# A change to a kernel

A Trainium2 kernel in Tile for eight cores. Each change is traced through the code before it is run; then its result is given, and at the end why.

## The inputs

From the reference program:

~~~python
D_MODEL = 2048
BATCH = 1
SEQ = 256
DEPTH = 1
DEC_BATCH = 1
DEC_SEQ = 256
PAST_LEN = 128
GRID_W = 64
NA_HEADS = 8
NA_HEAD_DIM = 128
NA_WIN_H = 8
NA_WIN_W = 16
MLA_HEADS = 8
Q_LORA = 512
KV_LORA = 512
NOPE_DIM = 128
ROPE_DIM = 64
V_DIM = 128
ROPE_BASE = 10000.0
Q_BLOCK = 128
N_EXPERTS = 16
EC_CAPACITY = 2
EXPERT_FF = 1024
EPS = 1e-6
NA_WIDTH = NA_HEADS * NA_HEAD_DIM
MLA_WIDTH = MLA_HEADS * V_DIM
MIX_WIDTH = NA_WIDTH + MLA_WIDTH
QK_DIM = NOPE_DIM + ROPE_DIM
P_TOTAL = 3 * NA_WIDTH + Q_LORA + KV_LORA + ROPE_DIM
SPLITS = (NA_WIDTH, 2 * NA_WIDTH, 3 * NA_WIDTH, 3 * NA_WIDTH + Q_LORA, 3 * NA_WIDTH + Q_LORA + KV_LORA)
kernel_name = 'hymba_na_mla_expert_choice_encoder'
_drawn_inputs = setup_float32
def setup_float32(seed: int = 0) -> dict:
    key = jax.random.key(0)
    ks = jax.random.split(key, 24)
    f32 = jnp.float32
    L = DEPTH
    def nrm(k, shape, fan_in):
        return jax.random.normal(k, shape, f32) * (fan_in ** -0.5)
    def gain(k, shape):
        return 1.0 + 0.05 * jax.random.normal(k, shape, f32)
    return {
        'x_prompt': jax.random.normal(ks[0], (BATCH, SEQ, D_MODEL), f32),
        'x_sample': jax.random.normal(ks[1], (DEC_BATCH, DEC_SEQ, D_MODEL), f32),
        'norm1_g': gain(ks[2], (L, D_MODEL)),
        'w_in': nrm(ks[3], (L, D_MODEL, P_TOTAL), D_MODEL),
        'na_q_norm': gain(ks[4], (L, NA_HEAD_DIM)),
        'na_k_norm': gain(ks[5], (L, NA_HEAD_DIM)),
        'na_rpb': 0.02 * jax.random.normal(ks[6], (L, NA_HEADS, 2 * NA_WIN_H - 1, 2 * NA_WIN_W - 1), f32),
        'q_a_norm': gain(ks[7], (L, Q_LORA)),
        'w_q_up': nrm(ks[8], (L, Q_LORA, MLA_HEADS * QK_DIM), Q_LORA),
        'kv_a_norm': gain(ks[9], (L, KV_LORA)),
        'w_kv_up': nrm(ks[10], (L, KV_LORA, MLA_HEADS * (NOPE_DIM + V_DIM)), KV_LORA),
        'mla_qn_norm': gain(ks[11], (L, NOPE_DIM)),
        'mla_qr_norm': gain(ks[12], (L, ROPE_DIM)),
        'mla_kn_norm': gain(ks[13], (L, NOPE_DIM)),
        'mla_kr_norm': gain(ks[14], (L, ROPE_DIM)),
        'na_out_norm': gain(ks[15], (L, NA_WIDTH)),
        'mla_out_norm': gain(ks[16], (L, MLA_WIDTH)),
        'w_out': nrm(ks[17], (L, MIX_WIDTH, D_MODEL), MIX_WIDTH),
        'norm2_g': gain(ks[18], (L, D_MODEL)),
        'w_router': nrm(ks[19], (L, D_MODEL, N_EXPERTS), D_MODEL),
        'w_gate': nrm(ks[20], (L, N_EXPERTS, D_MODEL, EXPERT_FF), D_MODEL),
        'w_up': nrm(ks[21], (L, N_EXPERTS, D_MODEL, EXPERT_FF), D_MODEL),
        'w_down': nrm(ks[22], (L, N_EXPERTS, EXPERT_FF, D_MODEL), EXPERT_FF),
    }
def setup_float32(seed=0):
    import zlib
    import numpy as np
    out = dict(_drawn_inputs(seed))
    spreads = {}
    factors = {'na_rpb': 3.702,
     'mla_qr_norm': 3.684,
     'mla_kr_norm': 3.103,
     'mla_qn_norm': 4.958,
     'mla_kn_norm': 4.629,
     'norm2_g': 2.785}
    for name, (base, spread) in spreads.items():
        noise = np.random.default_rng([zlib.crc32(name.encode()), seed]).standard_normal(out[name].shape)
        drawn = base * np.exp(spread * noise) if base else spread * noise
        out[name] = __import__('jax').numpy.asarray(drawn.astype(out[name].dtype))
    for name, factor in factors.items():
        out[name] = (out[name] * factor).astype(out[name].dtype)
    return out
def setup_inputs():
    return {k: jnp.asarray(v).astype(jnp.bfloat16) for k, v in setup_float32(0).items()}
~~~

## The kernel

This version passes the check below. Parts that the changes do not touch are left out, as marked.

~~~python
import numpy as np
from concourse.libnrt import PhysicalAddress, logical_to_physical_core_id
from concourse.kernels.custom_comms.operand import get_peer_info
from concourse import bass, mybir
CORES = ("core_a", "core_b", "hbm")
F32 = mybir.dt.float32
BF = mybir.dt.bfloat16
F16 = mybir.dt.float16
F32R = mybir.dt.float32r
ACT = mybir.ActivationFunctionType
ALU = mybir.AluOpType
AX = mybir.AxisListType
EPS = 1e-6
GROUPS = [list(range(8))]
KB = 1024
N_C = 15
CHUNK_AT = ([134 + 4 * i for i in range(N_C)] + [54 + 4 * i for i in range(7)] + [82 + 4 * i for i in range(9)]
            + [34, 38] + [42, 46, 50] + [0, 4, 8, 12])
def input_shard_spec():
    return {
        "na_rpb": (None, CORES, None, None),
        "q_a_norm": (None, ("core_b", "hbm")),
        "kv_a_norm": (None, ("core_b", "hbm")),
        "w_q_up": (None, None, CORES),
        "w_kv_up": (None, None, CORES),
        "na_out_norm": (None, CORES),
        "mla_out_norm": (None, CORES),
        "w_out": (None, None, CORES),
        "w_gate": (None, CORES, None, None),
        "w_up": (None, CORES, None, None),
        "w_down": (None, CORES, None, None),
    }
def _core(arm, logical):
    return PhysicalAddress.from_phys(logical_to_physical_core_id(logical, arm.node_id_4), node_id=arm.pa.node_id)
def _route(arm, src, dst):
    return get_peer_info(_core(arm, src), _core(arm, dst))
def _arrivals(arm, dst, srcs):
    base = arm.logical - arm.logical % 8
    return sum(bin(_route(arm, base + r, base + dst).peer_dma_mask).count("1") for r in srcs)
def _tables():
    i = np.arange(256)
    inv = (1.0 / (np.float32(10000.0) ** (np.arange(16, dtype=np.float32) / np.float32(16)))).astype(np.float32)
    ar = (i // 64).astype(np.float32)[:, None] * inv
    ac = (i % 64).astype(np.float32)[:, None] * inv
    tab = np.zeros((128, 256), np.float32)
    for d in range(64):
        a = ar if d < 32 else ac
        j = d % 16
        tab[d] = np.cos(a[:, j])
        tab[64 + d] = np.sin(a[:, j]) * (-1.0 if d % 32 < 16 else 1.0)
    eye = np.eye(128, dtype=np.float32)
    dup = (np.arange(128)[:, None] % 64 == np.arange(128)[None, :] % 64).astype(np.float32)
    rsum = (np.arange(128)[:, None] % 16 == np.arange(16)[None, :]).astype(np.float32)
    slot = (np.arange(128) % 32 + 1).astype(np.float32)[:, None]
    return tab, eye, dup, rsum, slot
def kernel(tc, ins, outs):
    nc = tc.nc
    pid = nc.partition_id()
    tab, eye, dup, rsum, slot = _tables()
    iota = np.tile(np.arange(1, 33, dtype=np.float32)[None], (128, 1))
# ... lines 61 to 75 left out
    with ExitStack() as ctx:
        sb = ctx.enter_context(tc.tile_pool(name="sb", bufs=1))
        ar = ctx.enter_context(tc.tile_pool(name="ar", bufs=1))
        wk = ctx.enter_context(tc.tile_pool(name="wk", bufs=3))
        def at(off, shape, dt, name, bufs=1):
            return ar.tile(shape, dt, name=name, tag=name, offset=int(off * KB), bufs=bufs)
        psp = ctx.enter_context(tc.tile_pool(name="ps", bufs=8, space=bass.MemoryType.PSUM))
        dr = ctx.enter_context(tc.tile_pool(name="dr", bufs=1, space=bass.MemoryType.DRAM))
        def ps(shape=(128, 512), dt=F32, name="ps"):
            return psp.tile(list(shape), dt, name=name, tag="ps")
        V, S, G, T = nc.vector, nc.scalar, nc.gpsimd, nc.tensor
        mm = T.matmul
        def rsq(out, in_, scale=1.0, bias=0.0):
            S.activation(out=out, in_=in_, func=ACT.Ln, scale=scale, bias=bias)
            S.activation(out=out, in_=out, func=ACT.Exp, scale=-0.5)
        S.preload_act_table_set("natural_log_exp_and_others")
        DEP = mybir.DependencyInfo(mybir.DependencyClass.Sync, mybir.DependencyReason.DATA)
        ORD = mybir.DependencyInfo(mybir.DependencyClass.NoSync, mybir.DependencyReason.DATA)
        pin = tc.keep_in_program_order
        win = ins["w_in"][0].rearrange("(k p) n -> p k n", p=128)
        wl = at(54, [128, 16, 128], BF, "wl")
        wpe = at(74, [128, 16, 64], BF, "wpe")
        wqkv = at(34, [128, 3, 16, 128], BF, "wqkv")
        x = at(178, [128, 4, 2048], BF, "x")
        eyef = sb.tile([128, 128], F32, name="eyef")
        gre = sb.tile([18, 128], BF, name="gre")
        grr = sb.tile([2, 128], BF, name="grr")
        grn = sb.tile([22, 128], BF, name="grn")
        S.dma_start(out=gre[0:16], in_=ins["norm1_g"][0].rearrange("(k p) -> k p", p=128))
        G.dma_start(out=eyef[:], in_=d_eye[:, :])
        nc.sync.dma_start(out=wl[:], in_=win[:, :, bass.ds(pid * 128 + 3072, 128)])
        S.dma_start(out=gre[16:17], in_=ins["q_a_norm"][0:1, :])
        S.dma_start(out=gre[17:18], in_=ins["kv_a_norm"][0:1, :])
        S.dma_start(out=grr[0:1, 0:64], in_=ins["mla_qr_norm"][0:1, :])
        S.dma_start(out=grr[1:2, 0:64], in_=ins["mla_kr_norm"][0:1, :])
        for s, k in enumerate(("x_prompt", "x_sample")):
            xv = ins[k][0].rearrange("(t p) d -> p t d", p=128)
            for t in range(2):
                nc.sync.dma_start(out=x[:, 2 * s + t], in_=xv[:, t])
        eyeb = sb.tile([128, 128], BF, name="eyeb")
        V.tensor_copy(out=eyeb[:], in_=eyef[:])
        eyeh = sb.tile([128, 128], F16, name="eyeh")
        V.tensor_copy(out=eyeh[:], in_=eyef[:])
        owt = sb.tile([128, 72], F32, name="owt")
        G.dma_start(out=owt[:], in_=d_own[bass.ds(pid * 128, 128), :])
        cstt = sb.tile([128, 435], F32, name="cstt")
        G.dma_start(out=cstt[:], in_=d_cst[:, :])
        rpbb = at(91.5, [64, 15, 31], BF, "rpbb")
        G.dma_start(out=rpbb[:], in_=ins["na_rpb"][0].rearrange("o a b -> o (a b)").to_broadcast([64, 465]).rearrange("o (a b) -> o a b", b=31))
        flg, tabo = owt[:, 0:1], owt[:, 1:65]
        esel = owt[0:48, 65:69].rearrange("p (s e) -> p s e", s=2)
        tabt, dupt, rsumt = cstt[:, 0:256], cstt[:, 256:384], cstt[:, 384:400]
        slott, iotat, half8t = cstt[:, 400:401], cstt[:, 401:433], cstt[0:8, 433:435]
        nc.sync.dma_start(out=wpe[:], in_=win[:, :, 4096:4160])
        for i in range(3):
            nc.sync.dma_start(out=wqkv[:, i], in_=win[:, :, bass.ds(pid * 128 + 1024 * i, 128)])
        for r, n in ((16, "na_q_norm"), (17, "na_k_norm"), (18, "mla_qn_norm"), (19, "mla_kn_norm"),
                     (20, "na_out_norm"), (21, "mla_out_norm")):
            G.dma_start(out=grn[r:r + 1], in_=ins[n][0:1, :])
        G.dma_start(out=grn[0:16], in_=ins["norm2_g"][0].rearrange("(k p) -> k p", p=128))
        rp = at(94.5, [64, 7, 128], BF, "rp")
        G.memset(rp[:], 0.0)
        G.tensor_copy(out=rp[:, :, 48:79], in_=rpbb[:, 4:11])
        dscr = dr.tile([64 * 896], BF, name="dscr")
        nc.sync.dma_start(out=dscr[:].rearrange("(a b) -> a b", a=64), in_=rp[:].rearrange("p a b -> p (a b)"))
        wq = at(82, [128, 4, 192], BF, "wq")
        nc.sync.dma_start(out=wq[:], in_=ins["w_q_up"][0].rearrange("(k p) n -> p k n", p=128))
        wkv = at(83.5, [128, 4, 256], BF, "wkv")
        nc.sync.dma_start(out=wkv[:], in_=ins["w_kv_up"][0].rearrange("(k p) n -> p k n", p=128))
        bias = at(90.5, [128, 2, 4, 64], BF, "bias")
        for rq in range(4):
            base = (3 - rq) * 128 + 63
            src = bass.AP(tensor=dscr[:].tensor, offset=dscr[:].offset + base, ap=[[895, 64], [128, 4], [1, 64]])
            nc.sync.dma_start(out=bias[(rq % 2) * 64:(rq % 2) * 64 + 64, rq // 2], in_=src)
        wo = at(46, [128, 16, 256], BF, "wo")
        wr = sb.tile([128, 2, 16], BF, name="wr")
        g2o = sb.tile([128, 2], BF, name="g2o")
        onesb = sb.tile([128, 128], BF, name="onesb")
        V.memset(onesb[:], 1.0)
        onesf = sb.tile([128, 128], F32, name="onesf")
        V.memset(onesf[:], 1.0)
        c8 = sb.tile([8, 128], F32, name="c8")
        V.memset(c8[:], 1.0 / 1024)
        wge = [ins["w_gate"][0, e].rearrange("(k p) f -> p k f", p=128) for e in range(2)]
        wue = [ins["w_up"][0, e].rearrange("(k p) f -> p k f", p=128) for e in range(2)]
        wde = [ins["w_down"][0, e].rearrange("(k p) f -> p k f", p=128) for e in range(2)]
        order = [(src[e][:, kq * 2:kq * 2 + 2]) for src in (wge, wue) for kq in range(8) for e in range(2)]
        order += [wde[e][:, kq:kq + 1] for kq in range(8) for e in range(2)]
        stream = []
        prev = []
        def push(count):
            for _ in range(count):
                n = len(stream)
                if n >= len(order):
                    return
                src = order[n]
                t = ar.tile([128, 2048], BF, name="wch", tag="wch%d" % n, offset=CHUNK_AT[n % len(CHUNK_AT)] * KB)
                i = nc.sync.dma_start(out=t[:].rearrange("p (k f) -> p k f", f=src.shape[2]), in_=src)
                depth = 3 if 5 <= n < 13 or n >= 30 else 2
                if len(prev) >= depth:
                    tc.add_manual_dep(i.ins, prev[-depth].ins.name, DEP, reason="pace")
                if prev:
                    tc.add_manual_dep(i.ins, prev[-1].ins.name, ORD, reason="order")
                prev.append(i)
                stream.append(t)
        gsw = grr[:, 64:128].rearrange("o (a b c) -> o a b c", a=2, b=2)
        gsr = grr[:, 0:64].rearrange("o (a b c) -> o a b c", a=2, b=2)
        g1c = sb.tile([128, 18], F32, name="g1c")
        g1b = g1c[:, 0:16].unsqueeze(2).to_broadcast([128, 16, 128])
        g1b6 = g1c[:, 0:16].unsqueeze(2).to_broadcast([128, 16, 64])
        lhi = wl
        llo = at(58, [128, 16, 128], BF, "llo")
        gl = sb.tile([128, 1], F32, name="gl")
        ssq = sb.tile([128, 4], F32, name="ssq")
        junk = at(70, [128, 2048], BF, "junk")
        xT = at(0, [128, 16, 512], BF, "xT")
        grc = sb.tile([128, 2], F32, name="grc")
        tk = sb.tile([128, 64], F32, name="tk")
# ... lines 194 to 198 left out
        def lf_mul(i):
            lfs[i] = at(118, [128, 4, 128], F32, "f5", 2)
            V.tensor_tensor(out=lfs[i][:], in0=wl[:, 4 * i:4 * i + 4], in1=g1b[:, 4 * i:4 * i + 4], op=ALU.mult)
            S.copy(out=lhi[:, 4 * i:4 * i + 4], in_=lfs[i][:])
        def lf_lo(i):
            V.tensor_tensor(out=llo[:, 4 * i:4 * i + 4], in0=lfs[i][:], in1=lhi[:, 4 * i:4 * i + 4], op=ALU.subtract)
        xps = {}
        def x_tr(t):
            for h in range(2):
                p = ps((128, 8, 128), BF)
                for kk in range(8):
                    T.transpose(p[:, kk], x[:, t, (h * 8 + kk) * 128:(h * 8 + kk + 1) * 128], eyeb[:])
                xps[t, h] = p
        def x_ev(t):
            S.copy(out=xT[:, 0:8, t * 128:(t + 1) * 128], in_=xps[t, 0][:])
            V.tensor_copy(out=xT[:, 8:16, t * 128:(t + 1) * 128], in_=xps[t, 1][:])
        def pf_mul(i):
            lfs[i] = at(118, [128, 8, 64], F32, "f5", 2)
            ks = slice(8 * i, 8 * i + 8)
            V.tensor_tensor(out=lfs[i][:], in0=wpe[:, ks], in1=g1b6[:, ks], op=ALU.mult)
            S.copy(out=phi[:, ks, 0:64], in_=lfs[i][:])
        def pf_lo(i):
            ks = slice(8 * i, 8 * i + 8)
            V.tensor_tensor(out=plo[:, ks, 0:64], in0=lfs[i][:], in1=phi[:, ks, 0:64], op=ALU.subtract)
        lat_ps = [ps((128, 256)) for _ in range(2)]
        def lat(s, hl):
            w = (lhi, llo)[hl]
            for k in range(16):
                mm(lat_ps[s][:], lhsT=w[:, k], rhs=xT[:, k, s * 256:(s + 1) * 256],
                   start=hl == 0 and k == 0, stop=hl == 1 and k == 15)
        def payload(s):
            a = slice(s * 256, (s + 1) * 256)
            b = slice(512 + s * 256, 512 + (s + 1) * 256)
            V.tensor_scalar(out=pay[:, a], in0=lat_ps[s][:], scalar1=gl[:], scalar2=None, op0=ALU.mult)
            V.scalar_tensor_tensor(out=pay[:, b], in0=lat_ps[s][:], scalar=gl[:], in1=pay[:, a], op0=ALU.mult, op1=ALU.subtract)
        E3 = {mybir.EngineType.PE, mybir.EngineType.DVE, mybir.EngineType.Activation}
        with tc.manual_schedule(engines=E3):
            p = ps((128, 18), BF)
            T.transpose(p[:], gre[:], eyeb[:18, :18])
            V.tensor_copy(out=g1c[:], in_=p[:])
            lf_mul(0)
# ... lines 240 to 275 left out
            xTo = at(76, [128, 16, 64], BF, "xTo")
            V.tensor_copy(out=xTo[:], in_=xT[:, :, bass.ds(pid * 64, 64)])
            gw = wqkv[:].bitcast(F16)
            def gw_act(i, ks):
                for k in ks:
                    S.activation(out=gw[:, i, k], in_=wqkv[:, i, k], func=ACT.Copy, scale=g1c[:, k:k + 1])
# ... lines 282 to 286 left out
            p = ps((128, 2), BF)
            T.transpose(p[:], grr[:], eyeb[:2, :2])
            V.tensor_copy(out=grc[:], in_=p[:])
            V.tensor_scalar(out=tk[:], in0=tabo, scalar1=grc[:, 1:2], scalar2=None, op0=ALU.mult)
# ... lines 291 to 296 left out
            p = ps((1, 512))
            mm(p[:], lhsT=onesb[:, 0:1], rhs=lsq[:], start=True, stop=True)
            pay2 = at(112.5, [1, 512], F32, "pay2")
            S.copy(out=pay2[:], in_=p[:])
            S.activation(out=junk[:], in_=x[:, 3], func=ACT.Square, accum_out=ssq[:, 3:4])
            kpt = sb.tile([128, 64], F32, name="kpt")
            V.tensor_tensor(out=kpt[:], in0=kp[:], in1=tk[:], op=ALU.mult)
            kps = sb.tile([64, 64], F32, name="kps")
# ... lines 305 to 310 left out
            def na_proj(i):
                raw = ps()
                for k in range(16):
                    mm(raw[:], lhsT=gw[:, i, k], rhs=xT[:, k], start=k == 0, stop=k == 15)
                raws.append(raw)
            na_proj(0)
            na_proj(1)
            ms1 = sb.tile([128, 4], F32, name="ms1")
            V.tensor_scalar(out=ms1[:], in0=ssq[:], scalar1=1.0 / 2048, scalar2=EPS, op0=ALU.mult, op1=ALU.add)
            p = ps((1, 512))
            for t in range(4):
                mm(p[:, t * 128:(t + 1) * 128], lhsT=ms1[:, t:t + 1], rhs=eyef[:], start=True, stop=True)
            eps1 = at(114.5, [1, 512], BF, "eps1")
            V.tensor_scalar(out=eps1[:], in0=p[:], scalar1=EPS, scalar2=None, op0=ALU.mult)
            eps1o = sb.tile([1, 64], BF, name="eps1o")
            V.tensor_copy(out=eps1o[:], in_=eps1[:, bass.ds(pid * 64, 64)])
            kd = ps((128, 64))
            mm(kd[:], lhsT=dupt, rhs=kpt[:], start=True, stop=True)
            pvT = ps()
            for k in range(16):
                mm(pvT[:], lhsT=gw[:, 2, k], rhs=xT[:, k], start=k == 0, stop=k == 15)
            km = ps((128, 64))
            mm(km[:], lhsT=onesf[0:64, :], rhs=kps[:], start=True, stop=False)
            mm(km[:], lhsT=onesb[0:1, :], rhs=eps1o[:], start=False, stop=True)
            kr = sb.tile([128, 64], F32, name="kr")
            rsq(kr[:], km[:])
            r1 = sb.tile([128, 4], F32, name="r1")
# ... lines 338 to 353 left out
        xres = sb.tile([128, 2, 512], BF, name="xres")
        pin(G.tensor_copy(out=xres[:], in_=xT[:, bass.ds(pid * 2, 2), :]))
        gc = sb.tile([128, 22], F32, name="gc")
        p = ps((128, 22), BF)
        pin(T.transpose(p[:], grn[:], eyeb[:22, :22]))
        pin(V.tensor_copy(out=gc[:], in_=p[:]))
        tq = sb.tile([128, 256], F32, name="tq")
        pin(G.tensor_scalar(out=tq[:], in0=tabt, scalar1=grc[:, 0:1], scalar2=None, op0=ALU.mult))
        half8b = sb.tile([8, 2], BF, name="half8b")
        pin(V.tensor_copy(out=half8b[:], in_=half8t))
        eselb = sb.tile([48, 2, 2], BF, name="eselb")
        pin(V.tensor_copy(out=eselb[:], in_=esel))
        onesr = sb.tile([128, 128], F32R, name="onesr")
        pin(V.tensor_copy(out=onesr[:], in_=onesf[:]))
# ... lines 368 to 374 left out
        pin(G.tensor_copy(out=wqp[:, :, 0:64], in_=wq[:, :, 128:192]))
# ... lines 376 to 379 left out
        push(N_C)
        nc.sync.dma_start(out=wo[:], in_=ins["w_out"][0].rearrange("(k p) n -> p k n", p=128))
        nc.sync.dma_start(out=wr[:], in_=ins["w_router"][0, bass.ds(pid * 256, 256), :].rearrange("(h p) e -> p h e", p=128))
        nc.sync.dma_start(out=g2o[:], in_=ins["norm2_g"][0, bass.ds(pid * 256, 256)].rearrange("(h p) -> p h", p=128))
        push(7)
        def nsq(raw, dt, scale, K=128):
            sq = at(92.5 if dt == BF else 94.5, [K, 512], dt, "sqb" if dt == BF else "sqf", 2)
            S.activation(out=sq[:], in_=raw[0:K], func=ACT.Square, scale=scale)
            return sq
        def nmm(sq, ones, epsrow, K=128):
            m = ps()
            mm(m[:], lhsT=ones[0:K, :], rhs=sq[:], start=True, stop=False)
            mm(m[:], lhsT=onesb[0:1, :], rhs=epsrow[:], start=False, stop=True)
            return m
        def nrr(m):
            rr = at(98.5, [128, 512], F32, "rr", 2)
            rsq(rr[:], m[:])
            return rr
        def nfin(raw, gain, rr, out):
            V.scalar_tensor_tensor(out=out, in0=raw[:], scalar=gain, in1=rr[:], op0=ALU.mult, op1=ALU.mult)
        def soft(sp, biased, scale):
            nm = wk.tile([128, 2], F32, name="nm", tag="nm")
            e = at(108.5, [128, 2, 256], F16, "e", 2)
            sm = wk.tile([128, 2], F32, name="sm", tag="sm")
            if biased:
                sc = at(102.5, [128, 2, 256], F32, "sc", 2)
                V.scalar_tensor_tensor(out=sc[:], in0=sp[:], scalar=scale, in1=bias[:].rearrange("p q r c -> p q (r c)"),
                                       op0=ALU.mult, op1=ALU.add)
                V.tensor_reduce(out=nm[:], in_=sc[:], axis=AX.X, op=ALU.max, negate=True)
                src, k = sc, 1.0
            else:
                V.tensor_reduce(out=nm[:], in_=sp[:], axis=AX.X, op=ALU.max, negate=True)
                V.tensor_scalar(out=nm[:], in0=nm[:], scalar1=scale, scalar2=None, op0=ALU.mult)
                src, k = sp, scale
            for q in range(2):
                S.activation(out=e[:, q], in_=src[:, q], func=ACT.Exp, bias=nm[:, q:q + 1], scale=k, accum_out=sm[:, q:q + 1])
            V.reciprocal(out=sm[:], in_=sm[:])
            for q in range(2):
                V.tensor_scalar(out=e[:, q], in0=e[:, q], scalar1=sm[:, q:q + 1], scalar2=None, op0=ALU.mult)
            return e
        def trans(e):
            tp = ps((128, 2, 2, 128), F16)
            for q in range(2):
                for kt in range(2):
                    T.transpose(tp[:, kt, q], e[:, q, kt * 128:(kt + 1) * 128], eyeh[:])
            pT = at(106.5, [128, 2, 256], F16, "pT", 2)
            V.tensor_copy(out=pT[:], in_=tp[:].rearrange("p a q c -> p a (q c)"))
            return pT
        def pv_mm(op, vt, pT, s):
            for kt in range(2):
                mm(op[:, s * 256:(s + 1) * 256], lhsT=vt[:, 2 * s + kt], rhs=pT[:, kt], start=kt == 0, stop=kt == 1)
        def o_fin(op, gcol, o_sb, ssrow):
            sq = at(122, [128, 512], BF, "b5", 2)
            S.activation(out=sq[:], in_=op[:], func=ACT.Square)
            V.tensor_scalar(out=o_sb, in0=op[:], scalar1=gcol, scalar2=None, op0=ALU.mult)
            p = ps((1, 512))
            mm(p[:], lhsT=onesb[:, 0:1], rhs=sq[:], start=True, stop=True)
            S.copy(out=ssrow, in_=p[:])
        def up(wts, base):
            out = ps()
            n = 0
            for k in range(4):
                for h in range(2):
                    mm(out[:], lhsT=wts(k), rhs=lall[:, base + k, h * 512:(h + 1) * 512], start=n == 0, stop=n == 7)
                    n += 1
            return out
        ona = at(124, [128, 512], F16, "ona")
        omla = at(125, [128, 512], F16, "omla")
# ... lines 448 to 450 left out
        with tc.manual_schedule(engines={mybir.EngineType.PE}):
# ... lines 452 to 458 left out
            lssb = sb.tile([8, 512], BF, name="lssb")
# ... lines 460 to 463 left out
            for i in range(2):
                D = ps((1, 512))
                mm(D[:], lhsT=half8b[:, i:i + 1], rhs=lssb[:], start=True, stop=False)
                mm(D[:], lhsT=onesb[0:1, 0:1], rhs=eps1[:], start=False, stop=True)
                ee = at(115.5 + i, [1, 512], BF, "eps2%d" % i)
                V.tensor_scalar(out=ee[:], in0=D[:], scalar1=EPS, scalar2=None, op0=ALU.mult)
# ... lines 470 to 475 left out
            for s in range(2):
                sp = ps((128, 2, 256))
                for q in range(2):
                    t = 2 * s + q
                    mm(sp[:, q], lhsT=qk[0][:, t * 128:(t + 1) * 128], rhs=qk[1][:, s * 256:(s + 1) * 256], start=True, stop=True)
                es.append(soft(sp, True, 128 ** -0.5))
            for t in range(4):
                S.activation(out=vna[:, t], in_=pv[:, t], func=ACT.Copy, scale=r1[:, t:t + 1])
# ... lines 484 to 492 left out
            V.tensor_tensor(out=qpt[:].rearrange("p (s i) -> p s i", s=2), in0=qp[:].rearrange("p (s i) -> p s i", s=2),
                            in1=tq[:].unsqueeze(1).to_broadcast([128, 2, 256]), op=ALU.mult)
            nfin(kn, gc[:, 19:20], nrr(nmm(sq_kn, onesr, eps2[1])), qkT[:, 1])
            opn = ps()
            pT0 = trans(es[0])
            Dv = ps((128, 4))
            for t in range(4):
                mm(Dv[:, t:t + 1], lhsT=lss[:, t * 128:(t + 1) * 128], rhs=half8t[:, 1:2], start=True, stop=True)
            rkv = sb.tile([128, 4], F32, name="rkv")
            V.scalar_tensor_tensor(out=rkv[:], in0=ms1[:], scalar=EPS, in1=Dv[:], op0=ALU.mult, op1=ALU.add)
# ... lines 503 to 509 left out
            def vm_mm(t):
                n = 0
                for k in range(4):
                    for h in range(2):
                        mm(pvm[:, t], lhsT=lall[:, 4 + k, h * 512 + t * 128:h * 512 + (t + 1) * 128], rhs=wkv[:, k, 128:256],
                           start=n == 0, stop=n == 7)
                        n += 1
                S.activation(out=vm[:, t], in_=pvm[:, t], func=ACT.Copy, scale=rkv[:, t:t + 1])
# ... lines 518 to 524 left out
            for s in range(2):
                sp = ps((128, 2, 256))
                for q in range(2):
                    t = 2 * s + q
                    ks = slice(s * 256, (s + 1) * 256)
                    mm(sp[:, q], lhsT=qkT[:, 0, t * 128:(t + 1) * 128], rhs=qkT[:, 1, ks], start=True, stop=False)
                    mm(sp[:, q], lhsT=qkP[:, 0, t * 128:(t + 1) * 128], rhs=qkP[:, 1, ks], start=False, stop=True)
                es.append(soft(sp, False, 192 ** -0.5))
            opm = ps()
# ... lines 534 to 545 left out
        wr2 = sb.tile([128, 2, 16], F32, name="wr2")
        pin(G.tensor_tensor(out=wr2[:], in0=wr[:], in1=g2o[:].unsqueeze(2).to_broadcast([128, 2, 16]), op=ALU.mult))
        tA = at(42, [128, 2, 512], F32, "tA")
        hT = at(20, [128, 2, 512], F32, "hT")
        hTb = at(24, [128, 2, 512], BF, "hTb")
        g2f = sb.tile([128, 2], F32, name="g2f")
        pin(G.tensor_copy(out=g2f[:], in_=g2o[:]))
        lps = [ps((128, 4, 17)) for _ in range(2)]
        with tc.manual_schedule(engines={mybir.EngineType.PE}):
            for i in range(2):
                acc = []
                if i == 1:
                    m = ps()
                    mm(m[:], lhsT=c8[:], rhs=ossall[i][:], start=True, stop=True)
                for h in range(2):
                    a = ps()
# ... lines 562 to 564 left out
                    if i == 0 and h == 0:
                        m = ps()
                        mm(m[:], lhsT=c8[:], rhs=ossall[i][:], start=True, stop=True)
                rn = at(18, [128, 512], F32, "rn%d" % i)
                V.tensor_scalar(out=rn[:], in0=m[:], scalar1=EPS, scalar2=None, op0=ALU.add)
# ... lines 570 to 575 left out
                    else:
                        V.tensor_tensor(out=hT[:, h], in0=t1[:], in1=tA[:, h], op=ALU.add)
            hTg = at(118, [128, 2, 512], BF, "f5", 2)
            for h in range(2):
                hsq = at(122, [128, 512], BF, "b5", 2)
                S.activation(out=hsq[:], in_=hT[:, h], func=ACT.Square)
                S.activation(out=hTg[:, h], in_=hT[:, h], func=ACT.Copy, scale=g2f[:, h:h + 1])
                G.tensor_copy(out=hTb[:, h], in_=hT[:, h])
                for t in range(4):
                    mm(lps[h][:, t, 0:16], lhsT=hT[:, h, t * 128:(t + 1) * 128], rhs=wr2[:, h], start=True, stop=True)
                for t in range(4):
                    mm(lps[h][:, t, 16:17], lhsT=hsq[:, t * 128:(t + 1) * 128], rhs=onesb[:, 0:1], start=True, stop=True)
        lpay = at(28, [128, 68], F32, "lpay")
        lpay4 = lpay[:].rearrange("p (t e) -> p t e", t=4)
        S.copy(out=lpay4, in_=lps[0][:])
        V.tensor_tensor(out=lpay4, in0=lps[1][:], in1=lpay4, op=ALU.add)
        hown = at(26, [128, 4, 256], BF, "hown")
        hp = ps((128, 4, 256), BF)
        for t in range(4):
            for h in range(2):
                T.transpose(hp[:, t, h * 128:(h + 1) * 128], hTg[:, h, t * 128:(t + 1) * 128], eyeb[:])
        S.copy(out=hown[:], in_=hp[:])
        lpall = at(28.5, [128, 8, 68], F32, "lpall")
        hall = at(0, [128, 8, 1024], BF, "hall")
        with tc.collective(replica_groups=GROUPS, shared_outs=[lpall[:], hall[:]], sems=2) as cc:
            i0 = cc.remote_dma_broadcast_einops(lpall[:], lpay[:], remote_sem=cc.sems[0], repeat="R p f -> S p R f")
            i2 = cc.remote_dma_broadcast_einops(hall[:], hown[:].rearrange("p a f -> p (a f)"), remote_sem=cc.sems[1], repeat="R p f -> S p R f")
            cc.wait_inc(cc.sems[0], i0, acquire=[lpall[:]])
            cc.wait_inc(cc.sems[1], i2, acquire=[hall[:]])
        push(3)
        def warm(n, after=None):
            for i in range(n):
                w = mm(wps[:], lhsT=hTb[:, 0, 0:128], rhs=hTb[:, 0, 0:512], start=True, stop=True)
                if after is not None and i == 0:
                    tc.add_manual_dep(w.ins, after.ins.name, DEP, reason="warm")
        wps = ps()
        affT = at(20, [48, 256], F32, "affT")
        G.memset(affT[:], 0.0)
        sbf = at(18, [128, 4, 2, 2, 32], BF, "sbf")
        G.memset(sbf[:], 0.0)
        lg = sb.tile([128, 4, 17], F32, name="lg")
        V.tensor_reduce(out=lg[:].rearrange("p t e -> p (t e)"), in_=lpall[:].rearrange("p r f -> p f r"), axis=AX.X, op=ALU.add)
        r2 = sb.tile([128, 4], F32, name="r2")
        V.tensor_scalar(out=r2[:], in0=lg[:, :, 16], scalar1=1.0 / 2048, scalar2=EPS, op0=ALU.mult, op1=ALU.add)
        rsq(r2[:], r2[:])
        aff = sb.tile([128, 4, 16], F32, name="aff")
        V.tensor_tensor(out=aff[:], in0=lg[:, :, 0:16], in1=r2[:].unsqueeze(2).to_broadcast([128, 4, 16]), op=ALU.mult)
        mx = sb.tile([128, 4], F32, name="mx")
        V.tensor_reduce(out=mx[:], in_=aff[:], axis=AX.X, op=ALU.max)
        V.tensor_tensor(out=aff[:], in0=aff[:], in1=mx[:].unsqueeze(2).to_broadcast([128, 4, 16]), op=ALU.subtract)
        last_exp = S.activation(out=aff[:], in_=aff[:], func=ACT.Exp)
        pre = S.preload_act_table_set("silu_and_others")
        tc.add_manual_dep(pre.ins, last_exp.ins.name, ORD, reason="order")
        V.tensor_reduce(out=mx[:], in_=aff[:], axis=AX.X, op=ALU.add)
        V.reciprocal(out=mx[:], in_=mx[:])
        V.tensor_tensor(out=aff[:], in0=aff[:], in1=mx[:].unsqueeze(2).to_broadcast([128, 4, 16]), op=ALU.mult)
        at_ps = ps((48, 256))
        for t in range(4):
            s, q = t // 2, t % 2
            mm(at_ps[s * 32:s * 32 + 16, q * 128:(q + 1) * 128], lhsT=aff[:, t], rhs=eyef[:], start=True, stop=True)
        for s in range(2):
            (S.copy if s else V.tensor_copy)(out=affT[s * 32:s * 32 + 16], in_=at_ps[s * 32:s * 32 + 16])
        with tc.manual_schedule(engines={mybir.EngineType.PE}):
            og_ps = ps((128, 4, 2))
            for t in range(4):
                s, q = t // 2, t % 2
                mm(og_ps[:, t], lhsT=affT[:, q * 128:(q + 1) * 128], rhs=esel[:, s], start=True, stop=True)
            rg = sb.tile([128, 4, 3], F32, name="rg")
            rgb = sb.tile([128, 4, 2, 3], BF, name="rgb")
            S.copy(out=rg[:, :, 1:3], in_=og_ps[:])
            S.copy(out=rg[:, :, 0], in_=r2[:])
            S.copy(out=rgb[:, :, 0], in_=rg[:])
            G.tensor_tensor(out=rgb[:, :, 1], in0=rg[:], in1=rgb[:, :, 0], op=ALU.subtract)
            work = at(21, [48, 256], F32, "work")
            cur = affT
            m8 = sb.tile([48, 8], F32, name="m8")
            for it in range(4):
                V.max(out=m8[:], in_=cur[:])
                mr = V.match_replace(out=work[:], in_to_replace=m8[:], in_values=cur[:], imm_value=-1.0)
                cur = work
                warm(2, mr)
            mask = at(22, [48, 256], F32, "mask")
            V.tensor_scalar(out=mask[:], in0=work[:], scalar1=-1.0, scalar2=None, op0=ALU.is_equal)
            warm(1)
            posf = at(23, [48, 256], F32, "posf")
            V.tensor_tensor_scan(out=posf[:], data0=mask[:], data1=mask[:], initial=0.0, op0=ALU.add, op1=ALU.bypass)
            posb = sb.tile([48, 256], BF, name="posb")
            V.tensor_tensor(out=posb[:], in0=posf[:], in1=mask[:], op=ALU.mult)
            posd = dr.tile([48 * 256], BF, name="posd")
            G.dma_start(out=posd[:].rearrange("(a b) -> a b", a=48), in_=posb[:])
            ow_ps = ps((128, 4, 2))
            for t in range(4):
                s, q = t // 2, t % 2
                mm(ow_ps[:, t], lhsT=posb[:, q * 128:(q + 1) * 128], rhs=eselb[:, s], start=True, stop=True)
            ow = sb.tile([128, 4, 2], F32, name="ow")
            V.tensor_copy(out=ow[:], in_=ow_ps[:])
            for s in range(2):
                V.tensor_tensor(out=sbf[:, 2 * s:2 * s + 2, :, s], in0=iotat.unsqueeze(1).unsqueeze(1).to_broadcast([128, 2, 2, 32]),
                                in1=ow[:, 2 * s:2 * s + 2].unsqueeze(3).to_broadcast([128, 2, 2, 32]), op=ALU.is_equal)
        xeT = at(30, [128, 16, 128], BF, "xeT")
        for k4 in range(4):
            p = ps((128, 4, 128))
            for kk in range(4):
                k = k4 * 4 + kk
                for s in range(2):
                    for q in range(2):
                        t = 2 * s + q
                        o = t * 256 + (k % 2) * 128
                        mm(p[:, kk].rearrange("p (e s j) -> p e s j", e=2, s=2)[:, :, s], lhsT=hall[:, k // 2, o:o + 128], rhs=sbf[:, t, :, s],
                           start=q == 0, stop=q == 1)
            (S.copy if k4 % 2 else V.tensor_copy)(out=xeT[:, k4 * 4:k4 * 4 + 4], in_=p[:])
        push(4)
        gu = [[ps() for _ in range(2)] for _ in range(2)]
        def gu_mm(m, kq, nhs):
            ch = stream[m * 16 + kq * 2:m * 16 + kq * 2 + 2]
            for kk in range(2):
                k = kq * 2 + kk
                for nh in nhs:
                    for e in range(2):
                        mm(gu[m][nh][e * 64:(e + 1) * 64], lhsT=xeT[:, k, e * 64:(e + 1) * 64],
                           rhs=ch[e][:, kk * 1024 + nh * 512:kk * 1024 + (nh + 1) * 512], start=k == 0, stop=k == 15)
        hid = at(26, [128, 1024], BF, "hid")
        hidT = at(22, [128, 8, 128], BF, "hidT")
        def hid_mul(nh):
            V.scalar_tensor_tensor(out=hid[:, nh * 512:(nh + 1) * 512], in0=gu[1][nh][:], scalar=slv[:, 0:1], in1=sgs[nh][:],
                                   op0=ALU.mult, op1=ALU.mult)
        def hid_tr(nh):
            p = ps((128, 4, 128), BF)
            for kk in range(4):
                T.transpose(p[:, kk], hid[:, (nh * 4 + kk) * 128:(nh * 4 + kk + 1) * 128], eyeb[:])
            (V.tensor_copy if nh else S.copy)(out=hidT[:, nh * 4:nh * 4 + 4], in_=p[:])
        for kq in range(8):
            gu_mm(0, kq, (0, 1))
            push(2)
            if kq == 1:
                sl_ps = ps((128, 2, 3))
                for t in range(4):
                    mm(sl_ps[:].rearrange("p a b -> p (a b)"), lhsT=sbf[:, t].rearrange("p e s j -> p (e s j)"), rhs=rgb[:, t].rearrange("p a b -> p (a b)"),
                       start=t == 0, stop=t == 3)
                sl3 = sb.tile([128, 2, 3], F32, name="sl3")
                V.tensor_copy(out=sl3[:], in_=sl_ps[:])
                slv = sb.tile([128, 2], F32, name="slv")
                V.tensor_tensor(out=slv[:, 0:1], in0=sl3[:, 0, 0:1], in1=sl3[:, 1, 0:1], op=ALU.add)
                V.tensor_tensor(out=slv[0:64, 1:2], in0=sl3[0:64, 0, 1:2], in1=sl3[0:64, 1, 1:2], op=ALU.add)
                V.tensor_tensor(out=slv[64:128, 1:2], in0=sl3[64:128, 0, 2:3], in1=sl3[64:128, 1, 2:3], op=ALU.add)
        sgs = []
        for nh in range(2):
            sg = at(118, [128, 512], F32, "f5", 2)
            S.activation(out=sg[:], in_=gu[0][nh][:], func=ACT.Silu, scale=slv[:, 0:1])
            sgs.append(sg)
        with tc.manual_schedule(engines={mybir.EngineType.PE}):
            for kq in range(8):
                gu_mm(1, kq, (0,))
            hid_mul(0)
            for kq in range(8):
                gu_mm(1, kq, (1,))
                if kq == 5:
                    hid_tr(0)
            hid_mul(1)
            P = at(54, [128, 8, 2, 256], BF, "P")
            G.memset(P[:], 0.0)
            pbc = at(62, [128, 8, 256], BF, "pbc")
            for el in range(2):
                for s in range(2):
                    a = el * 64 + s * 32
                    src = bass.AP(tensor=posd[:].tensor, offset=posd[:].offset + (s * 32 + el) * 256, ap=[[0, 32], [512, 8], [1, 256]])
                    i_ = G.dma_start(out=pbc[a:a + 32], in_=src)
                    tc.add_manual_dep(i_.ins, prev[-4].ins.name, DEP, reason="late")
                    V.tensor_scalar(out=P[a:a + 32, :, s], in0=pbc[a:a + 32], scalar1=slott[a:a + 32], scalar2=None, op0=ALU.is_equal)
            dn = [ps() for _ in range(4)]
            ye = at(70, [128, 8, 256], BF, "ye")
            def dn_mm(k, n4):
                ch = stream[32 + k * 2:34 + k * 2]
                for e in range(2):
                    mm(dn[n4][e * 64:(e + 1) * 64], lhsT=hidT[:, k, e * 64:(e + 1) * 64],
                       rhs=ch[e][:, n4 * 512:(n4 + 1) * 512], start=k == 0, stop=k == 7)
            for k in range(5):
                if k == 3:
                    hid_tr(1)
                for n4 in range(4):
                    dn_mm(k, n4)
            for n4 in range(4):
                for k in range(5, 8):
                    dn_mm(k, n4)
                o = ye[:, n4 * 2:n4 * 2 + 2].rearrange("p a b -> p (a b)")
                if n4 == 3:
                    S.activation(out=o[:, 0:256], in_=dn[n4][:, 0:256], func=ACT.Copy, scale=slv[:, 1:2])
                    ye_last = V.tensor_scalar(out=o[:, 256:512], in0=dn[n4][:, 256:512], scalar1=slv[:, 1:2], scalar2=None, op0=ALU.mult)
                elif n4 % 2 == 0:
                    V.tensor_scalar(out=o, in0=dn[n4][:], scalar1=slv[:, 1:2], scalar2=None, op0=ALU.mult)
                else:
                    S.activation(out=o, in_=dn[n4][:], func=ACT.Copy, scale=slv[:, 1:2])
        yall = at(74, [128, 8, 256], BF, "yall")
        with tc.collective(replica_groups=GROUPS, shared_outs=[yall[:]], sems=1) as cc:
            for arm in tc.SwitchCoreId([mybir.EngineType.Pool]):
                rank = arm.logical % 8
                base = arm.logical - rank
                for r in range(8):
                    to = _route(arm, arm.logical, base + r)
                    cc.remote_dma(yall[:, rank], ye[:, r], remote_sem=cc.sems[0], pid=to.peer_pid,
                                  routing_id=to.peer_routing_id, dma_engine_mask=to.peer_dma_mask)
                cc.wait_inc(cc.sems[0], _arrivals(arm, rank, range(8)), acquire=[yall[:]])
        oown = at(78, [128, 4, 256], BF, "oown")
        fin = [ps((128, 256)) for _ in range(4)]
        for t in range(4):
            for h in range(2):
                mm(fin[t][:, h * 128:(h + 1) * 128], lhsT=hTb[:, h, t * 128:(t + 1) * 128], rhs=eyeb[:], start=h == 0, stop=False)
        warm(14, ye_last)
        for t in range(4):
            for R in range(8):
                mm(fin[t][:], lhsT=P[:, R, t // 2, (t % 2) * 128:(t % 2) * 128 + 128], rhs=yall[:, R], start=False, stop=R == 7)
            (S.copy if t % 2 else V.tensor_copy)(out=oown[:, t], in_=fin[t][:])
        oat = [at(82 + 4 * t, [128, 8, 256], BF, "oat%d" % t) for t in range(4)]
        with tc.collective(replica_groups=GROUPS, shared_outs=[o[:] for o in oat], sems=4) as cc:
            for arm in tc.SwitchCoreId([mybir.EngineType.Pool, mybir.EngineType.SP]):
                rank = arm.logical % 8
                base = arm.logical - rank
                if rank:
                    to = _route(arm, arm.logical, base)
                    for t in range(4):
                        cc.remote_dma(oat[t][:, rank], oown[:, t], remote_sem=cc.sems[t], pid=to.peer_pid,
                                      routing_id=to.peer_routing_id, dma_engine_mask=to.peer_dma_mask)
                else:
                    cc.wait_entry_barrier(synchronizes=[o[:] for o in oat])
                    total = _arrivals(arm, 0, range(1, 8))
                    for t in range(4):
                        cc.wait_inc(cc.sems[t], total, acquire=[oat[t][:]])
                        dst = outs[t // 2][0, (t % 2) * 128:(t % 2) * 128 + 128, :].rearrange("p (r f) -> p r f", r=8)
                        if t % 2:
                            own = outs[t // 2][0, :, 0:256].rearrange("(a p) f -> p a f", p=128)
                            nc.sync.dma_start(out=own, in_=oown[:, t - 1:t + 1])
                        nc.sync.dma_start(out=dst[:, 1:8], in_=oat[t][:, 1:8])
~~~

## The check

Each version is built for the chip and then run in the instruction-level simulator with its race detector on. The run must end, and the outputs must be finite and agree with the reference within bounds. A version can fail by a data race, a semaphore race, a deadlock, NaN or inf, wrong values, a read of memory that it has not written, or a refusal by the build. The simulator fills memory that was never written with NaN and refuses most reads of bytes that still belong to an earlier tile. Tile gives a tile its slot at its first write; tiles of one tag take their slots in the order in which the code first writes them, while other ready work may be reordered; a deadlock over slots is found when the kernel is built. The race detector takes semaphore waits and drains, with what follows from them, as order. Queue order serves between TensorE's matmuls and transposes, except in the row-tile case below; on another engine it does not order a compute instruction's write after an earlier compute instruction's read, whatever the distance. It also counts as data races, when nothing orders them, two engines on one PSUM bank and 32-partition quadrant, reads included; two matmuls from different row tiles of one tiling mode into one bank and quadrant; and two Pool instructions in which different Q7 cores both read or both write the same 16 partitions, the cores being counted from each operand's start partition. A wait on an engine's compute instruction covers its earlier compute instructions. Most reads of SBUF or PSUM bytes last written under another tensor's name are refused, padding included.

## Change 1, to the kernel above

~~~diff
--- before.py
+++ after.py
@@ -15,7 +15,7 @@
 KB = 1024
 N_C = 15
 CHUNK_AT = ([134 + 4 * i for i in range(N_C)] + [54 + 4 * i for i in range(7)] + [82 + 4 * i for i in range(9)]
-            + [34, 38] + [42, 46, 50] + [0, 4, 8, 12])
+            + [34, 38] + [42, 46, 50] + [8, 12])
 def input_shard_spec():
     return {
         "na_rpb": (None, CORES, None, None),
@@ -609,6 +609,18 @@
                 if after is not None and i == 0:
                     tc.add_manual_dep(w.ins, after.ins.name, DEP, reason="warm")
         wps = ps()
+        sel = at(16, [48, 8, 2, 2, 32], BF, "sel")
+        for s in range(2):
+            G.tensor_copy(out=sel[:, :, :, s].rearrange("p r e j -> p (r e) j"),
+                          in_=eyeb[0:48, s * 32:s * 32 + 16].unsqueeze(2).to_broadcast([48, 16, 32]))
+        P = at(0, [128, 8, 2, 256], BF, "P")
+        def comb_mm(R):
+            pp = ps((128, 2, 256))
+            for s in range(2):
+                mm(pp[:, s], lhsT=sel[s * 32:s * 32 + 16, R].rearrange("p e s j -> p (e s j)"), rhs=posb[s * 32:s * 32 + 16], start=True, stop=True)
+            return pp
+        def comb_eq(R, pp):
+            V.tensor_scalar(out=P[:, R], in0=pp[:], scalar1=slott, scalar2=None, op0=ALU.is_equal)
         affT = at(20, [48, 256], F32, "affT")
         G.memset(affT[:], 0.0)
         sbf = at(18, [128, 4, 2, 2, 32], BF, "sbf")
@@ -661,8 +673,6 @@
             V.tensor_tensor_scan(out=posf[:], data0=mask[:], data1=mask[:], initial=0.0, op0=ALU.add, op1=ALU.bypass)
             posb = sb.tile([48, 256], BF, name="posb")
             V.tensor_tensor(out=posb[:], in0=posf[:], in1=mask[:], op=ALU.mult)
-            posd = dr.tile([48 * 256], BF, name="posd")
-            G.dma_start(out=posd[:].rearrange("(a b) -> a b", a=48), in_=posb[:])
             ow_ps = ps((128, 4, 2))
             for t in range(4):
                 s, q = t // 2, t % 2
@@ -672,6 +682,7 @@
             for s in range(2):
                 V.tensor_tensor(out=sbf[:, 2 * s:2 * s + 2, :, s], in0=iotat.unsqueeze(1).unsqueeze(1).to_broadcast([128, 2, 2, 32]),
                                 in1=ow[:, 2 * s:2 * s + 2].unsqueeze(3).to_broadcast([128, 2, 2, 32]), op=ALU.is_equal)
+            cpp = [comb_mm(R) for R in range(3)]
         xeT = at(30, [128, 16, 128], BF, "xeT")
         for k4 in range(4):
             p = ps((128, 4, 128))
@@ -718,6 +729,8 @@
                 V.tensor_tensor(out=slv[:, 0:1], in0=sl3[:, 0, 0:1], in1=sl3[:, 1, 0:1], op=ALU.add)
                 V.tensor_tensor(out=slv[0:64, 1:2], in0=sl3[0:64, 0, 1:2], in1=sl3[0:64, 1, 1:2], op=ALU.add)
                 V.tensor_tensor(out=slv[64:128, 1:2], in0=sl3[64:128, 0, 2:3], in1=sl3[64:128, 1, 2:3], op=ALU.add)
+        for R in range(3):
+            comb_eq(R, cpp[R])
         sgs = []
         for nh in range(2):
             sg = at(118, [128, 512], F32, "f5", 2)
@@ -732,16 +745,6 @@
                 if kq == 5:
                     hid_tr(0)
             hid_mul(1)
-            P = at(54, [128, 8, 2, 256], BF, "P")
-            G.memset(P[:], 0.0)
-            pbc = at(62, [128, 8, 256], BF, "pbc")
-            for el in range(2):
-                for s in range(2):
-                    a = el * 64 + s * 32
-                    src = bass.AP(tensor=posd[:].tensor, offset=posd[:].offset + (s * 32 + el) * 256, ap=[[0, 32], [512, 8], [1, 256]])
-                    i_ = G.dma_start(out=pbc[a:a + 32], in_=src)
-                    tc.add_manual_dep(i_.ins, prev[-4].ins.name, DEP, reason="late")
-                    V.tensor_scalar(out=P[a:a + 32, :, s], in0=pbc[a:a + 32], scalar1=slott[a:a + 32], scalar2=None, op0=ALU.is_equal)
             dn = [ps() for _ in range(4)]
             ye = at(70, [128, 8, 256], BF, "ye")
             def dn_mm(k, n4):
@@ -749,14 +752,13 @@
                 for e in range(2):
                     mm(dn[n4][e * 64:(e + 1) * 64], lhsT=hidT[:, k, e * 64:(e + 1) * 64],
                        rhs=ch[e][:, n4 * 512:(n4 + 1) * 512], start=k == 0, stop=k == 7)
-            for k in range(5):
+            for k in range(7):
                 if k == 3:
                     hid_tr(1)
                 for n4 in range(4):
                     dn_mm(k, n4)
             for n4 in range(4):
-                for k in range(5, 8):
-                    dn_mm(k, n4)
+                dn_mm(7, n4)
                 o = ye[:, n4 * 2:n4 * 2 + 2].rearrange("p a b -> p (a b)")
                 if n4 == 3:
                     S.activation(out=o[:, 0:256], in_=dn[n4][:, 0:256], func=ACT.Copy, scale=slv[:, 1:2])
@@ -775,12 +777,13 @@
                     cc.remote_dma(yall[:, rank], ye[:, r], remote_sem=cc.sems[0], pid=to.peer_pid,
                                   routing_id=to.peer_routing_id, dma_engine_mask=to.peer_dma_mask)
                 cc.wait_inc(cc.sems[0], _arrivals(arm, rank, range(8)), acquire=[yall[:]])
+        for R in range(3, 8):
+            comb_eq(R, comb_mm(R))
         oown = at(78, [128, 4, 256], BF, "oown")
         fin = [ps((128, 256)) for _ in range(4)]
         for t in range(4):
             for h in range(2):
                 mm(fin[t][:, h * 128:(h + 1) * 128], lhsT=hTb[:, h, t * 128:(t + 1) * 128], rhs=eyeb[:], start=h == 0, stop=False)
-        warm(14, ye_last)
         for t in range(4):
             for R in range(8):
                 mm(fin[t][:], lhsT=P[:, R, t // 2, (t % 2) * 128:(t % 2) * 128 + 128], rhs=yall[:, R], start=False, stop=R == 7)
~~~

### Trace

1. Hunks in order.
 - `CHUNK_AT`: tail `[0, 4, 8, 12]` becomes `[8, 12]`; the list goes from 40 to 38 entries.
 - New after `wps`: `sel` at 16 KB, two Pool copies that fill it, `P` moved from 54 KB to 0 KB, helpers `comb_mm` (a `ps` tile, two matmuls) and `comb_eq` (a VectorE compare).
 - `posd` and its DMA are removed.
 - `cpp` is added: three `comb_mm` calls inside the PE manual schedule.
 - `comb_eq` for R = 0..2 is added after the gate loop.
 - The old `P` memset, `pbc`, its four DMAs and its four compares are removed.
 - The `dn` loops are split 7 + 1 instead of 5 + 3.
 - After the `yall` collective, `comb_eq(R, comb_mm(R))` is added for R = 3..7; `warm(14, ye_last)` goes.

2. Do the chunk places collide with `P`? `order` holds 32 + 16 = 48 chunks. With 38 places, chunk 35 is at 50, 36 at 8, 37 at 12, 38 at 134, and 47 wraps to index 9, which is 134 + 36 = 170. `P` is 8·2·256·2 = 8192 bytes, 0 to 8 KB; no chunk touches it now. Chunk 47 takes chunk 9's bytes. Chunk 9 is read by `gu_mm(0, 4, ...)`, since `stream[8:10]` is kq = 4. The printed pushes total 15 + 7 + 3 + 4 + 16 = 45, so at least three more stand among the left-out lines. Chunk 47 can come no earlier than the push after `gu_mm(0, 6)` if three are left out, later than kq = 4 in the code. That reuse is an ordinary tile dependency.

3. Does `P` at 0 overwrite `hall`? `hall` is 8·1024·2 = 16 KB, 0 to 16. Its last readers are the `xeT` matmuls, `lhsT=hall[:, k // 2, o:o + 128]`. The first write of `P` is `comb_eq(0, cpp[0])`, written after the whole gate loop. The slot is given at the first write, so the early `ar.tile` call takes nothing; the write follows `hall`'s release. Chunks 36 and 37 at 8 and 12 likewise wait for `hall`.

4. `sel` is 8·2·2·32·2 = 2048 bytes, 16 to 18 KB. `sbf` starts at 18 and `hall` ends at 16, so printed neighbours stay clear. Tiles in the left-out lines cannot be judged, though Tile would order an overlap.
 The two copies write `sel[:, :, :, s]`. Strides are r = 128, e = 64, j = 1, so `(r e)` merges to a step of 64 and the shape is [48, 16, 32], equal to the broadcast input. Both start at partition 0, so each Q7 core keeps the same partitions. All 48 rows and both s halves are written before any read.

5. Values. `sel[p, r, e, s, j]` = eye[p, 32s + 2r + e]. For rows 32s..32s+15 of `lhsT`, column (e, s', j) is nonzero only when s' = s. Hence `pp[(e, s', j), s]` is posb[32s + 2R + e] for s' = s and zero otherwise. The removed DMA read row (s·32 + el) + 2R, the same row. `slott` runs 1..32, so a zero never matches, which replaces the removed `G.memset(P[:], 0.0)`. Counts up to 32 are exact in bf16. `P` is fully written for all eight R before `fin` reads it. The numbers are right.

6. PSUM slots: `pp` is 2·256·4 = 2048 bytes, one bank. Do three held banks block? Live at the gate loop are `cpp` (3), `gu[0]` (2) and `sl_ps` (1), at most 6 of 8. The four `p` tiles of `xeT` come and go earlier, and `wps` now ends with `warm(1)`. `cpp` is released by `comb_eq` before the `gu[1]` tiles need room. No cycle over slots appears.

7. What do the two matmuls of `comb_mm` do on the array?
 `mm(pp[:, s], lhsT=sel[s * 32:s * 32 + 16, R]..., rhs=posb[s * 32:s * 32 + 16], start=True, stop=True)`.
 - R = 0, s = 0: operands start at partition 0, K = 16, M = 128, output columns 0..255 of the bank on partitions 0..127.
 - R = 0, s = 1: operands start at partition 32, K = 16, M = 128, output columns 256..511 of the same bank on the same partitions.
 The Trainium skill's page "TensorE: Matmul & The Clock Gate" takes the row position from the SBUF start partition of the operands, so the first lies on row tile 0 and the second on row tile 32. Both have the same K and M, hence one tiling mode, and both write all four quadrants of one bank.

8. Is there an order between them? Issue order alone does not serve: the check excepts row tiles from queue order. The Trainium skill's page "PSUM — Partial Sum Buffer" states that different row tiles cannot access one PSUM bank at the same time and that software must synchronise them; it reports a collision error or wrong sums. Tile gives two TensorE instructions queue order only. The only cross-engine inputs are `posb` (VectorE) and `sel` (Pool); both matmuls need the same ones, so no semaphore wait falls between s = 0 and s = 1. `manual_schedule` fixes the order on the queue and adds no completion wait. Disjoint columns do not help, since the conflict is by bank and quadrant.
 A middle trip, R = 3 after the collective, is the same pair; so is R = 7. Between trips the pairs go to separate tiles.

9. Could earlier code show that such pairs are harmless? `at_ps` uses `aff[:, t]` with K = 128 and differs in column position only. `km` uses `onesf[0:64, :]` and `onesb[0:1, :]`, both starting at row 0. `gu` and `dn` use K = 128 with 64-column tiles. In the printed lines nothing pairs two row positions on one bank; `comb_mm` is the first that does.

10. A side question: does `start=True` at s = 1 spoil the half of s = 0? It clears bits only, and nothing accumulates afterwards, so the data stay. That suspicion closes.

11. Remaining places. The removed DMAs take with them the pacing on `prev[-4]`, which nothing else used. In the `dn` split, k runs 0..6 and then 7 for each n4, with `start` at 0 and `stop` at 7 unchanged; `hid_tr(1)` at k = 3 still precedes dn_mm(4, ·), the first to read its half of `hidT`. `hTb` and `fin` are untouched. Each `comb_eq` reads one PSUM tensor into SBUF with an fp32 pointer scalar, which VectorE accepts.

12. Weighing. Values, space, slots and moved tiles hold. The pair in `comb_mm`, first met at R = 0 inside the manual schedule, puts two row tiles of one mode into one bank and quadrants with no wait between them, on every schedule. The expected failure is a data race in PSUM.

Verdict before the run: it fails with a data race (chance of passing: 6 in 100).

### Result

The version failed with a data race.

~~~text
concourse.bass_interp.WorkerRaceCondition: Worker process crashed during simulation: 1 (exit code 1), 2 (exit code 1), 3 (exit code 1), 4 (exit code 1), 5 (exit code 1), 6 (exit code 1), 7 (exit code 1), 8 (exit code 1)
Worker 1 raised bass_rust.PsumBankConflict: PSUM bank conflict (core 0): PE WRITE(ps_1136) and the earlier PE WRITE(ps_1136) both use PSUM bank 0, partitions 0-31, and nothing orders them: the earlier instruction is PE instruction #787 and engine PE is only synchronized with PE instructions through #755. PSUM collision: two Tensor Engine matmuls from different row tiles (stationary operands at SBUF partitions 0 and 32, tiling mode 32x128) write the same PSUM bank quadrant (partitions 0-127 and 0-127) without ordering. The PE array runs different row tiles of one tiling mode concurrently; on tr [cut]
Prior Instruction I-1137 :  PE Matmult out=[dt.float32@ps_1136_set:[[512, 128], [1, 256]]] in=[dt.bfloat16@posb_1125_set:[[256, 16], [1, 256]], dt.bfloat16@sel_1058_set:[[1024, 16], [1, 128]]] start_tensor_calc=True stop_tensor_calc=True tile_size=(32, 128) tile_position=(0, 0) ldweights=False  layer=timed_kernel
Current Instruction I-1138 :  PE Matmult out=[dt.float32@ps_1136_set+256:[[512, 128], [1, 256]]] in=[dt.bfloat16@posb_1125_set+8192:[[256, 16], [1, 256]], dt.bfloat16@sel_1058_set+32768:[[1024, 16], [1, 128]]] start_tensor_calc=True stop_tensor_calc=True tile_size=(32, 128) tile_position=(32, 0) ldweights=False  layer=timed_kernel
Prior Instruction Traceback:
File "kernel.py", line 685, in kernel
cpp = [comb_mm(R) for R in range(3)]
File "kernel.py", line 620, in comb_mm
mm(pp[:, s], lhsT=sel[s * 32:s * 32 + 16, R].rearrange("p e s j -> p (e s j)"), rhs=posb[s * 32:s * 32 + 16], start=True, stop=True)
~~~

## Trying a fix

Steps 7 and 8 found it: #787, I-1137, is `comb_mm(0)` at s = 0, `tile_position=(0, 0)`; I-1138 is s = 1 at (32, 0), in `ps_1136`, PE synchronised only through #755. The message is cut after "on tr". One row tile must serve both halves: zeroing the other sequence's rows in `rhs` allows one matmul without another bank.

~~~diff
--- before.py
+++ after.py
@@ -617,6 +617,5 @@
         def comb_mm(R):
             pp = ps((128, 2, 256))
-            for s in range(2):
-                mm(pp[:, s], lhsT=sel[s * 32:s * 32 + 16, R].rearrange("p e s j -> p (e s j)"), rhs=posb[s * 32:s * 32 + 16], start=True, stop=True)
+            mm(pp[:], lhsT=sel[:, R].rearrange("p e s j -> p (e s j)"), rhs=posz[:], start=True, stop=True)
             return pp
         def comb_eq(R, pp):
@@ -626,4 +625,6 @@
         sbf = at(18, [128, 4, 2, 2, 32], BF, "sbf")
         G.memset(sbf[:], 0.0)
+        posz = at(19, [48, 2, 256], BF, "posz")
+        G.memset(posz[:], 0.0)
         lg = sb.tile([128, 4, 17], F32, name="lg")
         V.tensor_reduce(out=lg[:].rearrange("p t e -> p (t e)"), in_=lpall[:].rearrange("p r f -> p f r"), axis=AX.X, op=ALU.add)
@@ -674,4 +675,6 @@
             posb = sb.tile([48, 256], BF, name="posb")
             V.tensor_tensor(out=posb[:], in0=posf[:], in1=mask[:], op=ALU.mult)
+            for s in range(2):
+                V.tensor_copy(out=posz[s * 32:s * 32 + 16, s], in_=posb[s * 32:s * 32 + 16])
             ow_ps = ps((128, 4, 2))
             for t in range(4):
~~~

Each `comb_mm` becomes one matmul with K = 48 from partition 0 and 512 output columns, one bank, so no second row tile exists. `posz` takes 1024 bytes at 19 KB, between `sbf`, which ends at 19, and `affT` at 20. Its memset covers rows 16 to 31 and the off blocks; the slot count is unchanged. The remaining risk is a fault in the later moved lines, which the first run never reached. Chance of passing: 85 in 100.

The patched version passed the check.

The run confirms that one 48-partition matmul per `comb_mm` with the zeroed `posz` passes, and that the later moved lines pass with it; the patched version was not run on a chip. The patch cures the fault. It adds a memset and two copies, which `comb_mm` must wait for, and keeps all of the change. The printed lines show no other such pair.

## Why change 1 failed

The deciding rule comes from the Trainium skill's page "PSUM — Partial Sum Buffer", and the check applies it too: two row tiles of one tiling mode may not write one bank and quadrant unordered, and queue order does not serve there. Before the change `P` was built from the `posd` DMAs and VectorE compares, so no selector matmul wrote PSUM for it.

A chip would be harmed too: the PSUM page measured collision errors on trn2 for two such writes at 4 or more fp32 columns per matmul, and these have 256 each.

The trace in hindsight. Steps 7 and 8 decided it and hold: they name the start partitions, the one mode, the shared bank and the missing wait, with R = 0 as the first trip. Recounted: `order` has 32 + 16 = 48 chunks, `CHUNK_AT` 38 places, chunk 47 at 134 + 36 = 170, printed pushes 45, `P` 8192 bytes, `sel` 2048 bytes, `pp` 2048 bytes. Step 2 and part of step 4 rested on left-out lines and said so. The bound in step 2 is one turn loose: if three pushes are left out, 32 chunks are pushed before the gate loop, and chunk 47 comes in the push after `gu_mm(0, 7)`; with more left out it comes earlier, and that the reuse is an ordinary tile dependency stands either way. The patched version keeps the same `P`, `sel` and three `cpp` tiles, which settles for the simulator the doubts over space, slots and the moved `P`.

To carry over. When two matmuls write one PSUM bank, as when one is split over slices of the contraction partitions, work out each one's row tile from the start partition and size of its operands; two row tiles of one mode writing one PSUM bank and quadrant need a wait or an explicit drain between them, even on disjoint columns.
